# A change to a kernel

A Trainium2 kernel in raw Bass. Each change is traced through the code before it is run; then its result is given, and at the end why.

## The inputs

From the reference program:

~~~python
D_MODEL = 1024
BATCH = 1
SEQ = 256
DEPTH = 2
N_EVEN = (DEPTH + 1) // 2
N_ODD = DEPTH // 2
CONV_WIDTH = 4
NORM_EPS = 1e-6
LRU_WIDTH = D_MODEL
LRU_BLOCKS = 16
LRU_BLOCK = LRU_WIDTH // LRU_BLOCKS
LRU_C = 8.0
SSD_WIDTH = D_MODEL
SSD_HEAD_DIM = 64
SSD_HEADS = SSD_WIDTH // SSD_HEAD_DIM
SSD_GROUPS = 2
SSD_STATE = 128
SSD_CHUNK = 128
SSD_CONV_CH = SSD_WIDTH + 2 * SSD_GROUPS * SSD_STATE
REC_IN = 2 * LRU_WIDTH + SSD_WIDTH + SSD_CONV_CH + SSD_HEADS
REC_OUT = LRU_WIDTH + SSD_WIDTH
ATT_HEADS = 16
ATT_HEAD_DIM = D_MODEL // ATT_HEADS
ATT_WIDTH = ATT_HEADS * ATT_HEAD_DIM
ROPE_DIM = ATT_HEAD_DIM // 4
ROPE_THETA = 500000.0
DILATED_PATTERNS = ((128, 1), (512, 4), (2048, 16))
FFN_HIDDEN = -(-8 * D_MODEL // (3 * 256)) * 256
CHUNK = 64
Q_BLOCK = 128
MLA_HEADS = 8
MLA_Q_LORA = 512
MLA_KV_LORA = 256
MLA_NOPE = 128
MLA_ROPE = 64
MLA_V = 128
MLA_WIDTH = MLA_HEADS * MLA_V
ROPE_BASE = 10000.0
RWKV_HEAD = 64
RWKV_HEADS = D_MODEL // RWKV_HEAD
GLA_HEADS = 4
def setup_inputs(seed=0):
    out = dict(first_inputs(seed))
    for name, value in second_inputs(seed + 1).items():
        if name != "x":
            out[name + "_2"] = value
    return out
def setup_inputs(seed=0):
    import zlib
    import numpy as np
    out = dict(_drawn_inputs(seed))
    spreads = {}
    factors = {'lru_b_r': 8.0,
     'lru_b_i': 8.0,
     'att_norm': 3.026,
     'att_q_norm': 5.515,
     'att_k_norm': 5.918,
     'norm_post_2': 3.047,
     'rwkv_k_a_2': 4.559,
     'rwkv_r_k_2': 4.173}
    for name, (base, spread) in spreads.items():
        noise = np.random.default_rng([zlib.crc32(name.encode()), seed]).standard_normal(out[name].shape)
        drawn = base * np.exp(spread * noise) if base else spread * noise
        out[name] = jnp.asarray(drawn.astype(out[name].dtype))
    for name, factor in factors.items():
        out[name] = (out[name] * factor).astype(out[name].dtype)
    return out
~~~

## The kernel

This version passes the check below. Parts that the changes do not touch are left out, as marked.

~~~python
from contextlib import ExitStack
import numpy as np
import concourse.bass as bass
from concourse import mybir
F32 = mybir.dt.float32
F32R = mybir.dt.float32r
I32 = mybir.dt.int32
ALU = mybir.AluOpType
ACT = mybir.ActivationFunctionType
AX = mybir.AxisListType.X
P = 128
T = 256
TT = T // P
D = 1024
DK = D // P
COLS = 256
EPS = 1e-6
GN_EPS = 64e-5
FFN = 2816
# ... lines 20 to 75 left out
    at, n = {}, 0
    for name, a in parts.items():
        at[name] = (n, n + a.shape[1])
# ... lines 79 to 90 left out
    at, pack, row = {}, 0, 0
# ... lines 92 to 94 left out
        at[name] = (pack, row, n)
# ... lines 96 to 101 left out
IN_AT = {}
# ... lines 103 to 107 left out
    def __init__(self, sem):
        self.sem, self.counts = sem, {}
    def due(self, eng, n=1):
        k = self.counts[id(eng)] = self.counts.get(id(eng), 0) + n
        return k
class Banks:
    def __init__(self, tiles, full, free):
        self.banks, self.filled, self.emptied = list(zip(tiles, full, free)), 0, 0
    def fill(self):
        tile, full, free = self.banks[self.filled % len(self.banks)]
        self.filled += 1
        return tile, free, full.sem
    def empty(self):
        self.emptied += 1
        return self.banks[(self.emptied - 1) % len(self.banks)]
def program(nc, A, out, stop=None):
    with ExitStack() as ctx:
        def sem(name):
            return Count(ctx.enter_context(nc.semaphore(name)))
# ... lines 127 to 129 left out
        COMMON = CONST.shape[1] + PACKS * P + 2 * DK * T + 6 * T + 4 + 56
        common = ctx.enter_context(nc.sbuf_tensor("common", [P, COMMON], F32))
        with nc.sbuf_tensor("arena", [P, AR - COMMON], F32) as arena:
            pass
        KD_ = FFN // P
        UNIT, RAWS, HIGHS = DK * P, 5, 3
        WHOLE = 2 * KD_ * COLS + 2 * 2 * T
        SPLIT_AT, SPLIT = COMMON + WHOLE, 2 * 2 * DK * COLS + 2 * DK * T + 2 * KD_ * T
        psum = [ctx.enter_context(nc.psum_tensor(f"bank{i}", [P, 512], F32))[:, :] for i in range(8)]
# ... lines 139 to 157 left out
        def rounded(*shape, at=None):
# ... lines 159 to 164 left out
            with ExitStack() as room:
                if at > COMMON:
                    room.enter_context(nc.sbuf_tensor(f"below_{views_made[0]}", [P, at - COMMON], F32))
                v = room.enter_context(nc.sbuf_tensor(f"rounded_{views_made[0]}", [P, n], F32R))
            return shaped(v[:, :], shape)
        def apart(at, *shape):
            n = int(np.prod(shape))
            views_made[0] += 1
            with ExitStack() as room:
                room.enter_context(nc.sbuf_tensor(f"below_{views_made[0]}", [P, at - COMMON], F32))
                v = room.enter_context(nc.sbuf_tensor(f"apart_{views_made[0]}", [P, n], F32))
            return shaped(v[:, :], shape)
# ... lines 177 to 182 left out
        ident, ones, ones64, half, tri = (const(n) for n in ("ident", "ones", "ones64", "half", "tri"))
        cols = buf(PACKS * P)
        def col(name, i=0, n=1):
            name, _, l = name.partition("/")
# ... lines 187 to 189 left out
        X = buf(DK, T)
        H = buf(DK, T)
        STAT = buf(4, T)
        biases = buf(4)
# ... lines 194 to 198 left out
        with nc.sbuf_tensor("whole", [P, WHOLE], F32) as whole, nc.sbuf_tensor("parts", [P, SPLIT], F32R) as parts:
# ... lines 200 to 219 left out
        LAST, SUMS, RSTD = buf(16), buf(TT), buf(TT)
# ... lines 221 to 223 left out
        XTOK = spare[:, 0:TT * D].rearrange("p (a b) -> p a b", a=TT)
        XDTE = spare[:, TT * D:TT * D + D]
        BTOK = spare[:, 3 * D:3 * D + 2 * P].rearrange("p (a b) -> p a b", a=2)
# ... lines 227 to 241 stand in the diff
        place[0] = first_base
        Q, K, SQA, RS = (buf(DK, T) for _ in range(4))
        assert place[0] == SPLIT_AT + 4 * slot_floats
# ... lines 245 to 248 left out
        MX, SM = [buf(TT) for _ in range(2)], [buf(TT) for _ in range(4)]
        place[0] = AR - 2 * 3 * D - (PACKS - FIRST_PACKS) * P
        at_modulation = place[0]
        ADA_W, ADA_SUM, PACK2 = buf(2, 3 * D // 2), buf(2, 3 * D // 2), buf(PACKS - FIRST_PACKS, P)
        OUT_HIGHS = [rounded(UNIT, at=at_modulation + 3 * D + 15 + n * UNIT) for n in range(HIGHS)]
        place[0] = at_modulation
# ... lines 255 to 261 stand in the diff
        UNIT_RAW, UNIT_LOW = zip(*[in_place(UNIT) for _ in range(RAWS)])
        assert place[0] == base + WHOLE
# ... lines 264 to 321 left out
        SQT, _, RST = (buf(DK, T) for _ in range(3))
# ... lines 323 to 336 left out
        IU, BQ = ([x.rearrange("p x (k e) c -> p k e x c", e=2) for x in pair] for pair in (INV_UB, KV_UV))
        ZR = BDF
# ... lines 339 to 346 stand in the diff
        unit_used = sem("unit_used")
        layer_high, layer_split, layer_high_again = sem("layer_input_high"), sem("layer_input_split"), sem("layer_input_high_again")
        layer_raw, bonus_sums = sem("layer_input_raw"), sem("bonus_sums")
        vector_step, scalar_step = sem("vector_step_done"), sem("scalar_step_done")
        vbanks = Banks(psum[2:5], [sem(f"full_for_vector_{i}") for i in range(3)],
                       [sem(f"vector_emptied_{i}") for i in range(3)])
        abanks = Banks(psum[5:8], [sem(f"full_for_scalar_{i}") for i in range(3)],
# ... lines 354 to 386 left out
        hidden_ready = sem("hidden_ready")
# ... lines 388 to 419 left out
        rms_ready = sem("rms_ready")
# ... lines 421 to 426 left out
        act_squares = sem("act_squares")
# ... lines 428 to 437 left out
        scaled = sem("scaled")
# ... lines 439 to 445 stand in the diff
        ada_added = [sem("modulation_weights_added_a"), sem("modulation_weights_added_b")]
# ... lines 447 to 450 left out
        pe, dve, act, gp, sp = nc.tensor, nc.vector, nc.scalar, nc.gpsimd, nc.sync
        block = ctx.enter_context(nc.Block())
        def along(c, a, b):
# ... lines 454 to 496 stand in the diff
                self.by_token, self.high, self.per, self.highs = by_token, high, per, highs or UNIT_HIGH
            def through(self, more=0):
                return self.first + self.units - 1 + more
# ... lines 500 to 510 left out
        def load_units(job):
            for i in range(job.units):
                u = job.first + i
                if u >= RAWS:
                    sp.wait_ge(unit_used.sem, u - RAWS + 1)
                for to, frm in job.loads(i, UNIT_RAW[u % RAWS].rearrange("p (k c) -> p k c", k=job.kt)):
                    sp.dma_start(to, frm).then_inc(unit_landed[u % RAWS].sem, 16)
                if u == RAWS - 1:
                    load_rows_and_constants()
        def multiply_units(job, units=None, pieces=None, after=None):
# ... lines 521 to 545 left out
        def multiply_unit(job, i):
# ... lines 547 to 557 left out
            if job.by_token:
                pieces = x[0].shape[1] // job.kt
                at = i % pieces * job.kt
                for n in range(job.width // COLS):
# ... lines 562 to 565 left out
                    for t in range(TT):
                        for k in range(job.kt):
                            for a, b in passes:
                                begins = (at + k, a, b) == (0, 0, 0) and (t == 0 or pieces == 1)
                                ends = at + k == x[0].shape[1] - 1 and (a, b) == passes[-1]
# ... lines 571 to 602 left out
        def take_units(eng, job, step, before=None, only=None):
            for i in range(job.n) if only is None else only:
# ... lines 605 to 608 left out
                step(i, psum[s].rearrange("p (a b) -> p a b", a=2), taken[s].sem, (job.at + i) // 2)
# ... lines 610 to 619 left out
        def two(dst, i, lo=0, n=T):
            if isinstance(i, int):
                return dst[:, 2 * i:2 * i + 2, lo:lo + n]
            return dst[:, bass.ds(i * 2, 2), lo:lo + n]
# ... lines 624 to 627 left out
        def keep(dst, func, lo=0):
            return lambda i, bank, done, rounds: act.activation(two(dst, i, lo), bank, func).then_inc(done, 1)
        def keep_tokens(dst):
            return lambda i, bank, done, rounds: act.activation(tokens(dst, i), bank, ACT.Copy).then_inc(done, 1)
        def add_to_x(i, bank, done, rounds):
            dve.tensor_tensor(two(X, i), bank, two(X, i), ALU.add).then_inc(done, 1)
        def sums_pe(sq, nt, groups=1, ready=squares_ready):
            for g in range(groups):
                bank, free, done = abanks.fill()
                pe.wait_ge(free.sem, free.due(pe))
                for k in range(nt):
                    if k % 2 == 0:
# ... lines 640 to 645 stand in the diff
            return pe.matmul(bank[:, 0:T], ones, sq[:, k + 1, :], start=False, stop=k + 2 == nt)
        def logarithms_act():
            act.preload_act_table_set("natural_log_exp_and_others")
        def rms_act(n, groups=1, row=0, through=None):
            for g in range(row, row + groups):
                bank, full, free = abanks.empty()
                act.wait_ge(full.sem, full.due(act))
                act.activation(STAT[:, g, :], bank[:, 0:T], ACT.Ln, bias=biases[:, 0:1], scale=1.0 / n)\
                   .then_inc(free.sem, 1)
                act.wait_ge(free.sem, free.due(act))
            if through is not None:
                high_act(through)
            act.activation(STAT[:, row:row + groups, :], STAT[:, row:row + groups, :], ACT.Exp, scale=-0.5)\
               .then_inc(rms_ready.sem, 1)
            act.wait_ge(rms_ready.sem, rms_ready.due(act))
# ... lines 661 to 665 left out
        def gained_high_act(k, gain):
            act.activation(H_PARTS[0][:, k, :], X[:, k, :], ACT.Copy, scale=gain(k))\
               .then_inc(first_high.sem, 1)
        def gained_low_v(ks, gain):
            for k in ks:
                dve.wait_ge(first_high.sem, first_high.due(dve))
                dve.scalar_tensor_tensor(H_PARTS[1][:, k, :], X[:, k, :], gain(k), H_PARTS[0][:, k, :].bitcast(F32), ALU.mult, ALU.subtract)\
                   .then_inc(first_split.sem, 1)
        def square_pair_act(i):
            act.activation(two(H, i), two(X, i), ACT.Square)\
               .then_inc(act_squares.sem, 1)
        def stage_parts_act(job, gain, next_highs=None):
# ... lines 678 to 690 left out
        att_gain = lambda k: col("att_norm", k)
# ... lines 692 to 701 left out
        def head_sums_pe(sq, nt, banks, wait=True):
# ... lines 703 to 756 left out
        def unit_columns(w, lo, c=P, k=0):
# ... lines 758 to 762 left out
        def first_proj(w, n, lo, high, rhs=HX):
# ... lines 764 to 769 left out
        rec_oa = Stream(4, 8, MIX[:, 0:DK], unit_columns(A["rec_w_out"][0], 0))
        rec_ob = Stream(4, 8, (DIRECT_HIGH, DIRECT_LOW), unit_columns(A["rec_w_out"][0], 0, P, DK), high="scalar", highs=OUT_HIGHS)
# ... lines 772 to 787 stand in the diff
            w = A["w_in_2"][l]
# ... lines 789 to 798 left out
            def kr_loads(i, slot):
                frm = wv[:, :, IN_AT["kr"]:IN_AT["kr"] + 64]
                return [(slot[:, :, 0:64], frm), (slot[:, :, 64:128], frm)]
            def gv_loads(i, slot):
                lo = IN_AT["gv"] + i // 2 * COLS
# ... lines 804 to 808 left out
            return {
# ... lines 810 to 826 left out
                "go": merge("gla_w_o_2", (OG_HIGH, OG_LOW), "scalar"),
# ... lines 828 to 838 stand in the diff
            at += j.n
# ... lines 840 to 876 left out
        def attend_v(heads, scale, mask, sc, mx, sm, take):
            for i in range(heads + 4):
# ... lines 879 to 889 left out
                if 1 <= i <= heads:
                    dve.wait_ge(probs_ready.sem, probs_ready.due(dve))
                    sums = sm[(i - 1) % 3]
# ... lines 893 to 1078 left out
        def ssd_decays_pe(t, groups):
# ... lines 1080 to 1084 left out
            for h in groups:
                bank, free, done = vbanks.fill()
                pe.wait_ge(free.sem, free.due(pe))
                pe.matmul(bank, ones, flat(ADTRI[:, h:h + 4, :]), start=True, stop=True).then_inc(done, 1)
# ... lines 1089 to 1104 left out
        def ssd_out_pe(t):
            pe.wait_ge(ssd_operand.sem, ssd_operand.due(pe))
            for h in range(0, 16, 4):
                bank, free, done = vbanks.fill()
                pe.wait_ge(free.sem, free.due(pe))
                for n in range(4):
                    e = (h + n) // 2
                    o = bank[:, n * P:n * P + P]
                    last = pe.matmul(o, XTOK[:, t, e * P:e * P + P], SEG[:, h + n, :], start=True, stop=t == 0)
                    if t:
# ... lines 1115 to 1128 stand in the diff
            multiply_units(rec_xb0, pieces=(first_split, 2))
# ... lines 1130 to 1158 left out
            sums_pe(UU[:, 0:4], 4, ready=act_squares)
# ... lines 1160 to 1208 stand in the diff
            bank, free, done = abanks.fill()
            pe.wait_ge(free.sem, free.due(pe))
            sums = flat(ADA_SUM)
# ... lines 1212 to 1214 left out
        def turn_heads_pe(x):
            pe.wait_ge(head_normed.sem, head_normed.due(pe))
            for k in range(0, DK, 2):
                bank, free, done = vbanks.fill()
# ... lines 1219 to 1228 stand in the diff
            modulation_pe(0)
# ... lines 1230 to 1291 left out
        def fill_both(banks):
            pair = [banks.fill() for _ in range(2)]
# ... lines 1294 to 1669 left out
        def rec_v():
# ... lines 1671 to 1735 left out
            dve.wait_ge(rms_ready.sem, rms_ready.due(dve))
# ... lines 1737 to 1745 left out
            take_units(dve, rec_oa, add_to_x, only=range(3, 4))
# ... lines 1747 to 1753 stand in the diff
        def direct_norm_v(k):
# ... lines 1755 to 1761 left out
        def modulate_one_v(l, k, s):
            dve.wait_ge(ada_landed[s].sem, 16 * (l * DK + k + 1))
            if k == 0:
                if s == 0:
                    dve.wait_ge(condition_ready.sem, 1)
                    if l:
                        dve.wait_ge(modulation_summed.sem, l)
                dve.tensor_scalar(ADA_SUM[:, s, :], ADA_W[:, s, :], CA[:, 0:1], None, ALU.mult)\
                   .then_inc(ada_added[s].sem, 1)
            else:
                dve.wait_ge(ada_added[s].sem, l * DK + k)
                dve.scalar_tensor_tensor(ADA_SUM[:, s, :], ADA_W[:, s, :], CA[:, k:k + 1], ADA_SUM[:, s, :],
                    ALU.mult, ALU.add)\
                   .then_inc(ada_added[s].sem, 1)
# ... lines 1776 to 1862 left out
        def ssd_out_v(t):
            here = slice(t * P, t * P + P)
            for k in range(0, DK, 2):
# ... lines 1866 to 1874 left out
                if t:
# ... lines 1876 to 2003 stand in the diff
            dve.wait_ge(head_squares.sem, head_squares.due(dve))
        def scaled_halves_v(job, dst, more, only):
            def step(i, bank, done, rounds):
                dve.tensor_tensor(two(dst, i), bank, over(STAT[:, 0, :], 2, T), ALU.mult).then_inc(done, 1)
# ... lines 2008 to 2030 left out
        def attention_v():
            dve.wait_ge(later_constants.sem, later_constants.due(dve, 16))
            split_v(att_q.first + 3)
            dve.wait_ge(rms_ready.sem, rms_ready.due(dve))
# ... lines 2035 to 2048 left out
            split_v(att_v[1].through())
            rotate_v(K)
# ... lines 2051 to 2057 stand in the diff
            dve.tensor_scalar(k, src, 0.15915494309189535, magic, ALU.mult, ALU.add)\
               .then_inc(vector_step.sem, 1)
# ... lines 2060 to 2098 left out
        def merge_v(job, tmp, more, after=None):
            def step(i, bank, done, rounds):
# ... lines 2101 to 2104 left out
                dve.tensor_tensor(two(M, i), two(M, i), tile, ALU.add).then_inc(merged.sem, 1)
# ... lines 2106 to 2109 left out
        def mla_v(j, l):
# ... lines 2111 to 2119 left out
            more = 5
# ... lines 2121 to 2695 left out
        def rec_act():
# ... lines 2697 to 2792 left out
            for k in range(0, DK, 2):
                act.wait_ge(gated.sem, gated.due(act))
                act.activation(UU[:, k:k + 2, :], XD[:, k:k + 2, :], ACT.Square)\
                   .then_inc(act_squares.sem, 1)
# ... lines 2797 to 2800 left out
            for k in range(0, DK, 2):
                act.wait_ge(direct_normed.sem, direct_normed.due(act, 2))
# ... lines 2803 to 2811 stand in the diff
            act.wait_ge(full.sem, full.due(act))
# ... lines 2813 to 2828 left out
        def head_tokens_act(part, only):
            def step(i, bank, done, rounds):
# ... lines 2831 to 2834 left out
        def att_act():
# ... lines 2836 to 2856 left out
            head_tokens_act(1, range(1))
# ... lines 2858 to 2864 stand in the diff
        def mla_act(j, l):
# ... lines 2866 to 2892 left out
        def rwkv_act(j, l):
            n2 = lambda n: f"{n}_2/{l}"
            act.wait_ge(lora_zeroed.sem, lora_zeroed.due(act))
            act.dma_start(flat(W2)[0:64, 0:D], A["rwkv_w2_2"][l]).then_inc(lora_weights.sem, 16)
            act.dma_start(flat(W2)[64:128, D:2 * D], A["rwkv_a2_2"][l]).then_inc(lora_weights.sem, 16)
# ... lines 2898 to 3157 left out
~~~

## The check

Each version is built for the chip and then run in the instruction-level simulator with its race detector on. The run must end, and the outputs must be finite and agree with the reference within bounds. A version can fail by a data race, a semaphore race, a deadlock, NaN or inf, wrong values, a read of memory that it has not written, or a refusal by the build. The simulator fills memory that was never written with NaN and refuses most reads of bytes that still belong to an earlier tile.

## Change 1, to the kernel above

~~~diff
--- before.py
+++ after.py
@@ -227,15 +227,17 @@
         CBM = spare[:, 3 * D + 2 * P:3 * D + 4 * P].rearrange("p (a b) -> p a b", a=2)
         PREV = spare[:, 3 * D + 4 * P:4 * D + 4 * P].rearrange("p (a b) -> p a b", a=2)
         place[0] = first_base
-        WHOLE_AT, WHOLE_N = UNIT + UNIT // 2, KD_ * P
-        WHOLE_UP, WHOLE_DOWN = ([whole[:, WHOLE_AT + n * WHOLE_N:WHOLE_AT + n * WHOLE_N + k * c].rearrange("p (k c) -> p k c", k=k) for n in range(2)]
-                                for k, c in ((DK, COLS), (KD_, P)))
-        silu_g, hidden = (apart(SPLIT_AT + SPLIT + n * 2 * T, 2, T) for n in range(2))
+        slot_floats = DK * COLS
+        WHOLE_AT = HIGHS * UNIT
+        WHOLE_SLOTS = [whole[:, WHOLE_AT + n * slot_floats:WHOLE_AT + (n + 1) * slot_floats] for n in range(2)]
+        WHOLE_UP = [x.rearrange("p (k g c) -> p k g c", k=DK // 2, g=2) for x in WHOLE_SLOTS]
+        WHOLE_DOWN = [x.rearrange("p (k c) -> p k c", k=2) for x in WHOLE_SLOTS]
+        DOWN_TOK = WHOLE_SLOTS[1].rearrange("p (t d) -> p t d", t=TT)
+        silu_g, hidden = (apart(SPLIT_AT + SPLIT + n * 2 * T, TT, COLS) for n in range(2))
         assert SPLIT_AT + SPLIT + 4 * T <= AR - 2 * 3 * D - (PACKS - FIRST_PACKS) * P
-        slot_floats = DK * COLS
         part_slots = [[parts[:, (2 * s + e) * slot_floats:(2 * s + e + 1) * slot_floats] for e in range(2)] for s in range(2)]
-        UP_W = [[x.rearrange("p (k c) -> p k c", k=DK) for x in pair] for pair in part_slots]
-        DOWN_W = [[x[:, 0:KD_ // 2 * P].rearrange("p (k c) -> p k c", c=P) for x in pair] for pair in part_slots]
+        UP_W = [[x.rearrange("p (k c) -> p k c", k=DK // 2) for x in pair] for pair in part_slots]
+        DOWN_W = [[x.rearrange("p (k c) -> p k c", k=2) for x in pair] for pair in part_slots]
         H_PARTS = [parts[:, (4 + e) * slot_floats:(5 + e) * slot_floats].rearrange("p (k t) -> p k t", t=T) for e in range(2)]
         hidden_at = 6 * slot_floats
         HIDDEN_PARTS = [parts[:, hidden_at + e * KD_ * T:hidden_at + (e + 1) * KD_ * T].rearrange("p (k t) -> p k t", t=T) for e in range(2)]
@@ -255,7 +257,7 @@
         ADTRI, SEG, ECS = (buf(16, P) for _ in range(3))
         assert top_of_recurrent <= AR - 2 * 3 * D - (PACKS - FIRST_PACKS) * P
         place[0] = base
-        assert WHOLE_AT + 2 * WHOLE_N <= HIGHS * UNIT + 2 * DK * T
+        assert WHOLE_AT + 2 * slot_floats <= HIGHS * UNIT + 2 * DK * T
         lent = place[0]
         UNIT_HIGH = [rounded(UNIT) for _ in range(HIGHS)]
         HX = [rounded(DK, T) for _ in range(2)]
@@ -339,8 +341,11 @@
         TMP = [flat(V_)[:, n * 512:n * 512 + 512].rearrange("p (a b) -> p a b", a=2) for n in range(2)]
         TMPG = [flat(GE)[:, n * 512:n * 512 + 512].rearrange("p (a b) -> p a b", a=2) for n in range(2)]
         landed = [sem("weights_landed_a"), sem("weights_landed_b")]
-        product = [sem("half_product_a"), sem("half_product_b")]
-        evicted = [sem("half_evicted_a"), sem("half_evicted_b")]
+        slot_used = [sem("weight_slot_used_a"), sem("weight_slot_used_b")]
+        first_tokens_full = sem("first_tokens_up_full")
+        up_evicted = [sem("up_evicted_first_tokens"), sem("up_evicted_second_tokens")]
+        hidden_turned, down_half_full = sem("hidden_turned"), sem("down_half_full")
+        down_kept, x_added = sem("down_kept"), sem("x_added")
         taken = [sem("half_taken_a"), sem("half_taken_b")]
         unit_landed = [sem(f"unit_landed_{i}") for i in range(RAWS)]
         unit_high, unit_high_s, unit_low = sem("unit_high_by_vector"), sem("unit_high_by_scalar"), sem("unit_low")
@@ -439,7 +444,6 @@
         scales_ready = sem("scales_ready")
         hi_ready = [sem("weights_hi_ready_a"), sem("weights_hi_ready_b")]
         lo_ready = [sem("weights_lo_ready_a"), sem("weights_lo_ready_b")]
-        first_part_used = sem("first_part_used")
         gate_silu, scale_turned = sem("gate_silu"), sem("scale_turned")
         hidden_hi_ready = sem("hidden_hi_ready")
         ada_landed = [sem("modulation_weights_landed_a"), sem("modulation_weights_landed_b")]
@@ -454,43 +458,35 @@
             return c.unsqueeze(2).to_broadcast([P, a, b])
         def over(c, a, b):
             return c.unsqueeze(1).to_broadcast([P, a, b])
-        class Job:
-            def __init__(self, n, loads):
-                self.n, self.loads, self.per = n, loads, 1
+        def up_fill(l, s, j):
+            return l * SLOT_FILLS[s] + j
+        def down_fill(l, u):
+            return l * SLOT_FILLS[u % 2] + UPS + u // 2
+        def landed_fills(s, f):
+            l, at = divmod(f, SLOT_FILLS[s])
+            return 16 * (f + 1 + l * UPS + min(at + 1, UPS))
+        def load_up_half(l, s, j):
+            f = up_fill(l, s, j)
+            if f:
+                sp.wait_ge(lo_ready[s].sem, f)
+            up = A["ffn_w_gate_up"][l].rearrange("(k p) (g n) -> p k g n", p=P, g=2)
+            for g in range(2):
+                sp.dma_start(WHOLE_UP[s][:, :, g, :], up[:, s * 4:s * 4 + 4, g, j * COLS:(j + 1) * COLS]).then_inc(landed[s].sem, 16)
         def load_first_up(l):
             sp.wait_ge(unit_used.sem, last_split[l] + 1)
             for s in range(2):
-                for to, frm in ffn_up[l].loads(s, WHOLE_UP[s]):
-                    sp.dma_start(to, frm).then_inc(landed[s].sem, 16)
+                load_up_half(l, s, 0)
         def load_up(l):
-            job, turns = ffn_up[l], turns_before[l]
-            with sp.Fori(1, UPS) as j:
+            for j in range(1, UPS):
                 for s in range(2):
-                    sp.wait_ge(lo_ready[s].sem, j + turns)
-                    for to, frm in job.loads(j * 2 + s, WHOLE_UP[s]):
-                        sp.dma_start(to, frm).then_inc(landed[s].sem, 16)
+                    load_up_half(l, s, j)
         def load_down(l):
-            job, turns = ffn_down[l], turns_before[l]
-            for q in range(2):
-                sp.wait_ge(lo_ready[q].sem, turns + UPS)
-                for to, frm in job.loads(q, WHOLE_DOWN[q]):
-                    sp.dma_start(to, frm).then_inc(landed[q].sem, 16)
-            with sp.Fori(1, DK // 2) as j:
-                for q in range(2):
-                    sp.wait_ge(lo_ready[1].sem, j * 2 + (turns + UPS + q - 1))
-                    for to, frm in job.loads(j * 2 + q, WHOLE_DOWN[q]):
-                        sp.dma_start(to, frm).then_inc(landed[q].sem, 16)
-        def landed_before(job, s):
-            return 16 * sum(j.per for j in all_jobs if j.at < job.at for i in range(j.n) if (j.at + i) % 2 == s)
+            down = A["ffn_w_down"][l].rearrange("(k p) n -> p k n", p=P)
+            for u in range(UPS):
+                sp.wait_ge(lo_ready[u % 2].sem, down_fill(l, u))
+                sp.dma_start(WHOLE_DOWN[u % 2], down[:, 2 * u:2 * u + 2, :]).then_inc(landed[u % 2].sem, 16)
         def halves(s, job):
             return (job.at + job.n + 1 - s) // 2
-        def column_loads(w, lo, c=COLS, step=COLS):
-            v = w.rearrange("(k p) n -> p k n", p=P)
-            kt = v.shape[1]
-            def loads(i, slot):
-                frm = v[:, :, lo + i * step:lo + i * step + c] if isinstance(i, int) else v[:, :, bass.ds(i * step + lo, c)]
-                return [(slot[:, 0:kt, 0:c], frm)]
-            return loads
         class Stream:
             def __init__(self, n, units, rhs, loads, kt=DK, width=P, by_token=False, high=None, per=1, highs=None):
                 self.n, self.units, self.rhs, self.loads, self.kt, self.width = n, units, rhs, loads, kt, width
@@ -640,6 +636,12 @@
                         pe.wait_ge(ready.sem, ready.due(pe))
                     last = pe.matmul(bank[:, 0:T], ones, sq[:, g * nt + k, :], start=k == 0, stop=k == nt - 1)
                 last.then_inc(done, 1)
+        def token_pair_pe(bank, sq, k):
+            pe.wait_ge(act_squares.sem, act_squares.due(pe))
+            for kk in (k, k + 1):
+                for t in range(TT):
+                    last = pe.matmul(bank[:, t:t + 1], sq[:, kk, t * P:t * P + P], ones[:, 0:1], start=(kk, t) == (0, 0), stop=kk == DK - 1, skip_group_check=True)
+            return last
         def sum_pair_pe(bank, sq, k, nt):
             pe.wait_ge(act_squares.sem, act_squares.due(pe))
             pe.matmul(bank[:, 0:T], ones, sq[:, k, :], start=k == 0, stop=False)
@@ -772,16 +774,8 @@
         att_q, att_k = (first_proj(w_qkv, 4, n * D, "scalar", H_PARTS) for n in range(2))
         att_v = [Stream(2, 4, H_PARTS, token_columns(w_qkv, 2 * D + n * 512), kt=4, width=COLS, high="scalar", by_token=True) for n in range(2)]
         att_out = Stream(4, 8, O, unit_columns(A["att_w_out"][0], 0))
-        def ffn_loads(l):
-            up = A["ffn_w_gate_up"][l].rearrange("(k p) n -> p k n", p=P)
-            def loads(i, slot):
-                lo = 0 if slot is WHOLE_UP[0] else FFN - COLS // 2
-                return [(slot[:, 0:DK, :], up[:, :, bass.ds(i * (COLS // 2) + lo, COLS)])]
-            return loads
-        ffn_up = [Job(2 * FFN // COLS, ffn_loads(l)) for l in range(2)]
-        ffn_down = [Job(DK, column_loads(A["ffn_w_down"][l], 0, P, P)) for l in range(2)]
         UPS = KD_ // 2
-        turns_before = [l * (UPS + DK) for l in range(2)]
+        SLOT_FILLS = [UPS + (UPS + 1) // 2, UPS + UPS // 2]
         stages = [[rec_xb0, rec_xb1, rec_x, rec_dt, rec_gate, rec_za, rec_zb, rec_oa, rec_ob], [att_q, att_k, *att_v, att_out]]
         stage_out = [rec_ob, att_out]
         def second_jobs(l):
@@ -828,11 +822,6 @@
                 "out": merge("w_out_2", (M_HIGH, M_LOW), "scalar"),
             }
         second = [second_jobs(l) for l in range(2)]
-        at = 0
-        all_jobs = [ffn_up[0], ffn_down[0], ffn_up[1], ffn_down[1]]
-        for j in all_jobs:
-            j.at = at
-            at += j.n
         at, job_of = 0, []
         for j in [*stages[0], *stages[1]] + [j for l in range(2) for j in second[l].values()]:
             j.at, j.first = at, len(job_of)
@@ -1115,14 +1104,16 @@
                         last = pe.matmul(o, PREV[:, e // 4, (e % 4) * P:(e % 4) * P + P], ECS[:, h + n, :], start=False, stop=True)
                 last.then_inc(done, 1)
         def out_and_squares_pe(job, sq, pieces=None):
-            bank, done = out_but_last_squares_pe(job, sq, pieces)
-            sum_pair_pe(bank, sq, DK - 2, DK).then_inc(done, 1)
-        def out_but_last_squares_pe(job, sq, pieces=None, begun=False, summed_at=(2, 4, 6)):
+            def feature_pair(bank, sq, k):
+                return sum_pair_pe(bank, sq, k, DK)
+            bank, done = out_but_last_squares_pe(job, sq, pieces, sum_pair=feature_pair)
+            feature_pair(bank, sq, DK - 2).then_inc(done, 1)
+        def out_but_last_squares_pe(job, sq, pieces=None, begun=False, summed_at=(2, 4, 6), sum_pair=token_pair_pe):
             bank, free, done = abanks.fill()
             pe.wait_ge(free.sem, free.due(pe))
             def sum_before_last(i):
                 if i in summed_at:
-                    sum_pair_pe(bank, sq, 2 * summed_at.index(i), DK)
+                    sum_pair(bank, sq, 2 * summed_at.index(i))
             multiply_units(job, range(2, job.units) if begun else None, pieces, sum_before_last)
             return bank, done
         def rec_pe():
@@ -1160,49 +1151,89 @@
             sums_pe(UU[:, 4:8], 4, ready=act_squares)
             multiply_units(rec_oa, range(6, 8))
             return out_but_last_squares_pe(rec_ob, H, (direct_split, 1), summed_at=(3, 5, 7))
-        def three_passes(bank, weights, m, n, x, start, stop):
-            for k in range(n):
-                w_hi, w_lo = (w[:, k, m] for w in weights)
-                x_hi, x_lo = (e[:, k, :] for e in x)
-                pe.matmul(bank, w_hi, x_hi, start=start and k == 0, stop=False)
-                pe.matmul(bank, w_hi, x_lo, start=False, stop=False)
-                last = pe.matmul(bank, w_lo, x_hi, start=False, stop=stop and k == n - 1)
+        PASSES = ((0, 0), (0, 1), (1, 0))
+        turned_banks = []
+        def up_products_pe(s, t, ks=range(DK // 2)):
+            for k in ks:
+                for a, b in PASSES:
+                    last = pe.matmul(psum[t], H_PARTS[a][:, 4 * s + k, t * P:t * P + P], UP_W[s][b][:, k, :],
+                                     start=(s, k, a, b) == (0, 0, 0, 0), stop=(s, k, a) == (1, 3, 1))
             return last
+        def turn_hidden_pe(l, j):
+            for t in range(TT):
+                pe.wait_ge(up_evicted[t].sem, l * UPS + j + 1)
+            bank, free, _ = vbanks.fill()
+            turned_banks.append(bank)
+            pe.wait_ge(free.sem, free.due(pe))
+            for m in range(2):
+                for t in range(TT):
+                    last = pe.transpose(bank[:, m * T + t * P:m * T + t * P + P], hidden[:, t, m * P:m * P + P], ident)
+            last.then_inc(hidden_turned.sem, 1)
+        def down_products_pe(u, bank, t, cs, ends=False):
+            for kk in range(2):
+                k = 2 * u + kk
+                for a, b in PASSES:
+                    for c in cs:
+                        last = pe.matmul(bank[t][c], HIDDEN_PARTS[a][:, k, t * P:t * P + P], DOWN_W[u % 2][b][:, kk, c * 512:c * 512 + 512],
+                                         start=(k, a, b) == (0, 0, 0), stop=ends and kk == 1 and a == 1)
+            return last
+        def turn_down_pe(c):
+            for i in range(2):
+                bank, free, done = vbanks.fill()
+                pe.wait_ge(free.sem, free.due(pe))
+                for n in range(2):
+                    for t in range(TT):
+                        at = c * 512 + (2 * i + n) * P
+                        last = pe.transpose(bank[:, n * T + t * P:n * T + t * P + P], DOWN_TOK[:, t, at:at + P], ident)
+                last.then_inc(done, 1)
         def ffn_pe(l, sums, summed):
-            up, down, turns = ffn_up[l].at // 2, ffn_down[l].at // 2, turns_before[l]
-            pe.wait_ge(lo_ready[0].sem, turns + 1)
+            for s in range(2):
+                pe.wait_ge(lo_ready[s].sem, up_fill(l, s, 0) + 1)
             pe.wait_ge(taken[0].sem, halves(0, stage_out[l]))
             for k in range(0, DK, 2):
                 pe.wait_ge(first_split.sem, first_split.due(pe, 2))
-                for m in range(2):
-                    for a, b in ((0, 0), (0, 1), (1, 0)):
-                        for kk in (k, k + 1):
-                            last = pe.matmul(psum[0][:, m * T:m * T + T], UP_W[0][a][:, kk, m * P:m * P + P], H_PARTS[b][:, kk, :],
-                                             start=(m, kk, a, b) == (0, 0, 0, 0), stop=kk == DK - 1 and a == 1, skip_group_check=True)
-            last.then_inc(product[0].sem, 1)
-            sum_pair_pe(sums, H, DK - 2, DK).then_inc(summed, 1)
-            def up_half(s, j):
-                pe.wait_ge(lo_ready[s].sem, j + (turns + 1))
-                for m in range(2):
-                    last = three_passes(psum[s][:, m * T:m * T + T], UP_W[s], slice(m * P, m * P + P), DK, H_PARTS, True, True)
-                last.then_inc(product[s].sem, 1)
+                last = up_products_pe(k // 4, 0, (k % 4, k % 4 + 1))
+            last.then_inc(first_tokens_full.sem, 1)
+            token_pair_pe(sums, H, DK - 2).then_inc(summed, 1)
             pe.wait_ge(taken[1].sem, halves(1, stage_out[l]))
-            up_half(1, 0)
-            with pe.Fori(1, UPS) as j:
-                for s in range(2):
-                    pe.wait_ge(evicted[s].sem, j + up)
-                    up_half(s, j)
-            with pe.Fori(0, DK // 2) as j:
-                for q in range(2):
-                    pe.wait_ge(hidden_ready.sem, UPS * l + (UPS + 1) // 2)
-                    pe.wait_ge(evicted[q].sem, j + down)
-                    pe.wait_ge(lo_ready[0].sem, j * 2 + (turns + UPS + q + 1))
-                    three_passes(psum[q][:, 0:T], DOWN_W[0], slice(0, P), UPS, [x[:, 0:UPS] for x in HIDDEN_PARTS], True, False)\
-                        .then_inc(first_part_used.sem, 1)
-                    pe.wait_ge(hidden_ready.sem, UPS * (l + 1))
-                    pe.wait_ge(lo_ready[1].sem, j * 2 + (turns + UPS + q + 1))
-                    three_passes(psum[q][:, 0:T], DOWN_W[1], slice(0, P), UPS, [x[:, UPS:] for x in HIDDEN_PARTS], False, True)\
-                        .then_inc(product[q].sem, 1)
+            for s in range(2):
+                up_products_pe(s, 1).then_inc(slot_used[s].sem, 1)
+            for j in range(1, UPS):
+                pe.wait_ge(lo_ready[0].sem, up_fill(l, 0, j) + 1)
+                pe.wait_ge(up_evicted[0].sem, l * UPS + j)
+                up_products_pe(0, 0)
+                turn_hidden_pe(l, j - 1)
+                pe.wait_ge(up_evicted[1].sem, l * UPS + j)
+                up_products_pe(0, 1).then_inc(slot_used[0].sem, 1)
+                pe.wait_ge(lo_ready[1].sem, up_fill(l, 1, j) + 1)
+                up_products_pe(1, 0).then_inc(first_tokens_full.sem, 1)
+                up_products_pe(1, 1).then_inc(slot_used[1].sem, 1)
+            upper = [abanks.fill() for _ in range(TT)]
+            for _, free, _ in upper:
+                pe.wait_ge(free.sem, free.due(pe))
+            bank = [[psum[t], upper[t][0]] for t in range(TT)]
+            for u in range(UPS - 1):
+                pe.wait_ge(lo_ready[u % 2].sem, down_fill(l, u) + 1)
+                pe.wait_ge(hidden_ready.sem, l * UPS + u + 1)
+                for t in range(TT):
+                    if u == 0:
+                        pe.wait_ge(up_evicted[t].sem, (l + 1) * UPS)
+                    last = down_products_pe(u, bank, t, range(2))
+                    if (u, t) == (0, 1):
+                        turn_hidden_pe(l, UPS - 1)
+                last.then_inc(slot_used[u % 2].sem, 1)
+            u = UPS - 1
+            pe.wait_ge(lo_ready[u % 2].sem, down_fill(l, u) + 1)
+            pe.wait_ge(hidden_ready.sem, l * UPS + u + 1)
+            for t in range(TT):
+                down_products_pe(u, bank, t, (0,), True).then_inc(down_half_full.sem, 1)
+            down_products_pe(u, bank, 0, (1,), True).then_inc(upper[0][2], 1)
+            pe.wait_ge(down_kept.sem, 4 * l + 2)
+            turn_down_pe(0)
+            last = down_products_pe(u, bank, 1, (1,), True)
+            last.then_inc(upper[1][2], 1)
+            pe.wait_ge(down_kept.sem, 4 * l + 4)
+            turn_down_pe(1)
         def modulation_pe(l):
             for s in range(2):
                 pe.wait_ge(ada_added[s].sem, (l + 1) * DK)
@@ -1219,10 +1250,8 @@
                 pe.wait_ge(free.sem, free.due(pe))
                 pe.matmul(bank, const("att_rot"), flat(x[:, k:k + 2, :]), start=True, stop=True).then_inc(done, 1)
         def att_pe():
-            pe.wait_ge(evicted[0].sem, (ffn_down[0].at + DK) // 2)
             first_units_by_pieces(att_q, first_split, 2)
             sums_pe(H, DK, ready=act_squares)
-            pe.wait_ge(evicted[1].sem, (ffn_down[0].at + DK) // 2)
             multiply_units(att_q, range(2, 8))
             pe.wait_ge(scale_turned.sem, scale_turned.due(pe))
             turn_pe([STAT[:, 0, t * P:t * P + P] for t in range(TT)], abanks)
@@ -1747,7 +1776,7 @@
             split_v(rec_ob.first + 3)
             for i in range(rec_ob.n):
                 if i in (1, 2):
-                    up_low_v(0, i - 1, 0)
+                    low_fill_v(i - 1, 0)
                 take_units(dve, rec_ob, add_to_x, only=[i])
                 gained_low_v((2 * i, 2 * i + 1), ffn_gain(0))
                 split_v(min(rec_ob.first + 2 * i + 5, rec_ob.through()))
@@ -1876,128 +1905,119 @@
                     dve.tensor_tensor(XD[:, k:k + 2, :], XD[:, k:k + 2, :], Z[:, k:k + 2, :], ALU.mult)\
                        .then_inc(gated.sem, 1)
                     dve.wait_ge(gated.sem, gated.due(dve))
-        def up_low_v(l, s, turn):
-            dve.wait_ge(hi_ready[s].sem, turn + (turns_before[l] + 1))
-            dve.tensor_tensor(UP_W[s][1], WHOLE_UP[s], UP_W[s][0].bitcast(F32), ALU.subtract)\
+        def low_fill_v(s, f):
+            dve.wait_ge(hi_ready[s].sem, f + 1)
+            dve.tensor_tensor(part_slots[s][1], WHOLE_SLOTS[s], part_slots[s][0].bitcast(F32), ALU.subtract)\
                .then_inc(lo_ready[s].sem, 1)
         def ffn_v(l):
-            up, down, turns = ffn_up[l].at // 2, ffn_down[l].at // 2, turns_before[l]
-            def down_low_part(j, q, h):
-                dve.wait_ge(hi_ready[h].sem, j * 2 + (turns + UPS + q + 1))
-                dve.tensor_tensor(DOWN_W[h][1], WHOLE_DOWN[q][:, h * UPS:h * UPS + UPS, :], DOWN_W[h][0].bitcast(F32), ALU.subtract)\
-                   .then_inc(lo_ready[h].sem, 1)
-            def up_turn(j, more):
-                dve.wait_ge(product[0].sem, j + (up + 1))
-                dve.tensor_tensor(silu_g, psum[0].rearrange("p (a b) -> p a b", a=2), over(STAT[:, 0, :], 2, T), ALU.mult)\
-                   .then_inc(evicted[0].sem, 1)
-                if more:
-                    up_low_v(l, 0, j + 1)
-                else:
-                    down_low_part(0, 0, 0)
-                dve.wait_ge(product[1].sem, j + (up + 1))
-                dve.wait_ge(gate_silu.sem, gate_silu.due(dve))
-                dve.tensor_tensor(hidden, psum[1].rearrange("p (a b) -> p a b", a=2), silu_g, ALU.mult)\
-                   .then_inc(evicted[1].sem, 1)
-                dve.wait_ge(evicted[1].sem, j + (up + 1))
-                dve.tensor_tensor(hidden, hidden, over(STAT[:, 0, :], 2, T), ALU.mult)\
-                   .then_inc(vector_step.sem, 1)
-                dve.wait_ge(vector_step.sem, vector_step.due(dve))
-                dve.tensor_copy(two(HIDDEN_PARTS[0], j), hidden)\
-                   .then_inc(hidden_hi_ready.sem, 1)
-                dve.wait_ge(hidden_hi_ready.sem, j + (UPS * l + 1))
-                dve.tensor_tensor(two(HIDDEN_PARTS[1], j), hidden, two(HIDDEN_PARTS[0], j).bitcast(F32), ALU.subtract)\
-                   .then_inc(hidden_ready.sem, 1)
-                dve.wait_ge(hidden_ready.sem, j + (UPS * l + 1))
-                if more:
-                    up_low_v(l, 1, j + 1)
-                else:
-                    down_low_part(0, 0, 1)
+            def next_fill(s, j):
+                low_fill_v(s, up_fill(l, s, j + 1) if j < UPS - 1 else down_fill(l, s))
+            def gate_tokens(t, j):
+                dve.wait_ge(gate_silu.sem, 2 * (l * UPS + j) + t + 1)
+                dve.scalar_tensor_tensor(hidden[:, t, :], psum[t][:, COLS:], RSTD[:, t:t + 1], silu_g[:, t, :], ALU.mult, ALU.mult)\
+                   .then_inc(up_evicted[t].sem, 1)
+            def hidden_low(j):
+                bank, _, free = vbanks.empty()
+                dve.wait_ge(hidden_hi_ready.sem, l * UPS + j + 1)
+                dve.tensor_tensor(two(HIDDEN_PARTS[1], j), bank.rearrange("p (a b) -> p a b", a=2), two(HIDDEN_PARTS[0], j).bitcast(F32), ALU.subtract)\
+                   .then_inc(free.sem, 1)
+                dve.wait_ge(free.sem, free.due(dve))
+                dve.nop().then_inc(hidden_ready.sem, 1)
             dve.wait_ge(rms_ready.sem, rms_ready.due(dve))
             for j in range(UPS):
-                up_turn(j, j < UPS - 1)
+                next_fill(0, j)
+                gate_tokens(0, j)
+                gate_tokens(1, j)
+                next_fill(1, j)
+                hidden_low(j)
                 modulate_one_v(l, j // 2, j % 2)
-            def down_low_parts(j, q):
-                for h in range(2):
-                    down_low_part(j, q, h)
-            def down_add(j, q):
-                dve.wait_ge(product[q].sem, j + (down + 1))
-                tile = X[:, 2 * j + q, :] if isinstance(j, int) else X[:, bass.ds(j * 2 + q, 1), :].rearrange("p a b -> p (a b)")
-                dve.tensor_tensor(tile, psum[q][:, 0:T], tile, ALU.add)\
-                   .then_inc(evicted[q].sem, 1)
-            def next_input(j):
+            for u in range(2, UPS):
+                low_fill_v(u % 2, down_fill(l, u))
+                if UPS + u - 2 < 2 * DK:
+                    modulate_one_v(l, (UPS + u - 2) // 2, (UPS + u - 2) % 2)
+            def add_pair(i):
+                bank, full, free = vbanks.empty()
+                dve.wait_ge(full.sem, full.due(dve))
+                dve.tensor_tensor(two(X, i), bank.rearrange("p (a b) -> p a b", a=2), two(X, i), ALU.add)\
+                   .then_inc(free.sem, 1)
+                dve.wait_ge(free.sem, free.due(dve))
+                dve.nop().then_inc(x_added.sem, 1)
+            def next_input(i):
                 if l == 0:
-                    gained_low_v((2 * j, 2 * j + 1), att_gain)
-            for j in range(DK // 2 - 1):
-                down_low_parts(j, 1)
-                down_add(j, 0)
-                modulate_one_v(l, (UPS + 2 * j) // 2, (UPS + 2 * j) % 2)
-                if j:
-                    next_input(j - 1)
-                down_low_parts(j + 1, 0)
-                down_add(j, 1)
-                if UPS + 2 * j + 1 < 2 * DK:
-                    modulate_one_v(l, (UPS + 2 * j + 1) // 2, (UPS + 2 * j + 1) % 2)
-            down_low_parts(DK // 2 - 1, 1)
-            down_add(DK // 2 - 1, 0)
-            next_input(DK // 2 - 2)
+                    gained_low_v((2 * i, 2 * i + 1), att_gain)
             split_v((att_q, second[0]["cq"])[l].first + 1)
-            down_add(DK // 2 - 1, 1)
-            next_input(DK // 2 - 1)
-        def up_high_act(l, s, turn):
-            act.wait_ge(landed[s].sem, turn * 16 + (landed_before(ffn_up[l], s) + 16))
-            if turn:
-                act.wait_ge(product[s].sem, turn + ffn_up[l].at // 2)
-            act.activation(UP_W[s][0], WHOLE_UP[s], ACT.Copy)\
+            add_pair(0)
+            add_pair(1)
+            next_input(0)
+            next_input(1)
+            add_pair(2)
+            add_pair(3)
+            next_input(2)
+            next_input(3)
+        def high_fill_act(s, f):
+            act.wait_ge(landed[s].sem, landed_fills(s, f))
+            if f:
+                act.wait_ge(slot_used[s].sem, f)
+            act.activation(part_slots[s][0], WHOLE_SLOTS[s], ACT.Copy)\
                .then_inc(hi_ready[s].sem, 1)
+        def token_rms_act(n):
+            bank, full, free = abanks.empty()
+            act.wait_ge(full.sem, full.due(act))
+            act.activation(RSTD, bank[:, 0:TT], ACT.Ln, bias=biases[:, 0:1], scale=1.0 / n)\
+               .then_inc(free.sem, 1)
+            act.wait_ge(free.sem, free.due(act))
+            act.activation(RSTD, RSTD, ACT.Exp, scale=-0.5)\
+               .then_inc(rms_ready.sem, 1)
+            act.wait_ge(rms_ready.sem, rms_ready.due(act))
         def ffn_act(l):
-            up, down, turns = ffn_up[l].at // 2, ffn_down[l].at // 2, turns_before[l]
-            rms_act(D)
-            def up_turn(j, more):
-                if more:
-                    up_high_act(l, 0, j + 1)
-                else:
-                    act.wait_ge(landed[0].sem, landed_before(ffn_down[l], 0) + 16)
-                    down_high_part(0, 0, 0)
-                act.wait_ge(evicted[0].sem, j + (up + 1))
-                act.activation(silu_g, silu_g, ACT.Silu)\
+            def next_fill(s, j):
+                high_fill_act(s, up_fill(l, s, j + 1) if j < UPS - 1 else down_fill(l, s))
+            def gate_tokens(t):
+                act.activation(silu_g[:, t, :], psum[t][:, 0:COLS], ACT.Silu, scale=RSTD[:, t:t + 1])\
                    .then_inc(gate_silu.sem, 1)
-                if more:
-                    up_high_act(l, 1, j + 1)
-                else:
-                    down_high_part(0, 0, 1)
-            def down_high_part(j, q, h):
-                if j == q == 0:
-                    act.wait_ge(product[h].sem, up + UPS)
-                elif h == 0:
-                    act.wait_ge(first_part_used.sem, j * 2 + (DK * l + q))
-                elif q == 1:
-                    act.wait_ge(product[0].sem, j + (down + 1))
-                else:
-                    act.wait_ge(product[1].sem, j + down)
-                act.activation(DOWN_W[h][0], WHOLE_DOWN[q][:, h * UPS:h * UPS + UPS, :], ACT.Copy)\
-                   .then_inc(hi_ready[h].sem, 1)
-            def down_high_parts(j, q):
-                act.wait_ge(landed[q].sem, j * 16 + (landed_before(ffn_down[l], q) + 16))
-                for h in range(2):
-                    down_high_part(j, q, h)
-            def next_input(i):
-                for q in range(2):
-                    act.wait_ge(evicted[q].sem, i + (down + 1))
-                    if l == 0:
-                        gained_high_act(2 * i + q, att_gain)
-                square_pair_act(i)
+            def hidden_high(j):
+                act.wait_ge(hidden_turned.sem, l * UPS + j + 1)
+                act.activation(two(HIDDEN_PARTS[0], j), turned_banks[l * UPS + j].rearrange("p (a b) -> p a b", a=2), ACT.Copy)\
+                   .then_inc(hidden_hi_ready.sem, 1)
+            token_rms_act(D)
             for j in range(UPS):
-                up_turn(j, j < UPS - 1)
+                next_fill(0, j)
+                act.wait_ge(first_tokens_full.sem, l * UPS + j + 1)
+                gate_tokens(0)
+                act.wait_ge(slot_used[1].sem, up_fill(l, 1, j) + 1)
+                gate_tokens(1)
+                next_fill(1, j)
+                hidden_high(j)
             logarithms_act()
-            down_high_parts(0, 1)
-            for j in range(1, DK // 2):
-                down_high_parts(j, 0)
-                next_input(j - 1)
-                down_high_parts(j, 1)
-            act.wait_ge(lo_ready[1].sem, turns + UPS + DK - 1)
+            for u in range(2, UPS):
+                high_fill_act(u % 2, down_fill(l, u))
+            def keep_down(t, c, bank):
+                act.activation(DOWN_TOK[:, t, c * 512:c * 512 + 512], bank, ACT.Copy)\
+                   .then_inc(down_kept.sem, 1)
+            def next_high(i):
+                act.wait_ge(x_added.sem, 4 * l + i + 1)
+                if l == 0:
+                    for k in (2 * i, 2 * i + 1):
+                        gained_high_act(k, att_gain)
             if l == 0:
                 high_act(att_q.first + 1)
-            next_input(DK // 2 - 1)
+            for t in range(TT):
+                act.wait_ge(down_half_full.sem, 2 * l + t + 1)
+                keep_down(t, 0, psum[t])
+            upper = [abanks.empty() for _ in range(TT)]
+            for t in range(TT):
+                bank, full, free = upper[t]
+                act.wait_ge(full.sem, full.due(act))
+                keep_down(t, 1, bank)
+                act.wait_ge(down_kept.sem, 4 * l + 3 + t)
+                act.nop().then_inc(free.sem, 1)
+                free.due(act)
+                if t == 0:
+                    next_high(0)
+            square_pair_act(0)
+            for i in range(1, 4):
+                next_high(i)
+                square_pair_act(i)
         def square_heads_v(x, sq):
             dve.tensor_tensor(sq, x, x, ALU.mult)\
                .then_inc(head_squares.sem, 1)
@@ -2051,7 +2071,7 @@
             dve.nop().then_inc(keys_ready.sem, 1)
             attend_pairs_v()
             for s in range(2):
-                up_low_v(1, s, 0)
+                low_fill_v(s, up_fill(1, s, 0))
             stage_parts_v(att_out, ffn_gain(1))
         def reduce_angle_v(src, dst, k, tmp):
             magic = float(3 << 22)
@@ -2803,9 +2823,9 @@
                 act.activation(DIRECT_HIGH[:, k:k + 2, :], XD[:, k:k + 2, :], ACT.Copy)\
                    .then_inc(direct_high.sem, 1)
             high_act(rec_ob.first + 2)
-            up_high_act(0, 0, 0)
+            high_fill_act(0, 0)
             high_act(rec_ob.first + 3)
-            up_high_act(0, 1, 0)
+            high_fill_act(1, 0)
             stage_parts_act(rec_ob, ffn_gain(0), lambda i: high_act(min(rec_ob.first + 2 * i + 5, rec_ob.through())))
         def modulation_act(l):
             bank, full, free = abanks.empty()
@@ -2858,7 +2878,7 @@
             act.wait_ge(head_normed.sem, head_normed.due(act))
             attend_pairs_act()
             for s in range(2):
-                up_high_act(1, s, 0)
+                high_fill_act(s, up_fill(1, s, 0))
             stage_parts_act(att_out, ffn_gain(1))
         def keep_one(dst):
             return lambda i, bank, done, rounds: act.activation(dst, bank[0:dst.shape[0], 0, :], ACT.Copy).then_inc(done, 1)
~~~

### Trace

1. Hunks in order.
 - Layout: two `WHOLE_SLOTS` of 2048 floats at `HIGHS * UNIT`; `DOWN_TOK` is slot 1; `UP_W`, `DOWN_W`, `silu_g`, `hidden` are reshaped.
 - Assert on `WHOLE_AT`.
 - Semaphores: `product`, `evicted`, `first_part_used` go; `slot_used`, `first_tokens_full`, `up_evicted`, `hidden_turned`, `down_half_full`, `down_kept`, `x_added` come.
 - `Job` goes; `up_fill`, `down_fill`, `landed_fills` and new SP loads come.
 - `token_pair_pe` sums squares per token; `SLOT_FILLS` comes; the `at` numbering of `all_jobs` goes; `sum_pair` is a parameter.
 - `ffn_pe` is rewritten with tokens on partitions: psum[0:2], two `abanks` for the down upper halves, `vbanks` for transposes.
 - `att_pe` loses two `evicted` waits.
 - `low_fill_v`, `ffn_v`, `high_fill_act`, `token_rms_act`, `ffn_act` are new; `RSTD` is used in the FFN.
 - The callers in `rec_v`, `rec_act`, `attention_v` and `att_act` change names.

2. Layout sizes. `UNIT` is 1024, so the slots cover floats 3072 to 7168 after the base of `whole`; the assert gives 7168 <= 3072 + 4096. The old slots covered 1536 to 7168, so the new range is a subset. `WHOLE_UP` is 4 x 2 x 256 = 2048 and `WHOLE_DOWN` is 2 x 1024 = 2048. Both fit a `part_slots` entry, so shapes close.

3. Fill counts. `KD_` is 22, `UPS` is 11, `SLOT_FILLS` is [17, 16]. Do the DMA counts match? An up fill makes two increments of 16, a down fill one. `landed_fills(0, 0)` = 32, (0, 10) = 352, (0, 11) = 368, and (0, 17) = 16 * (18 + 11 + 1) = 480, which is 448 for layer 0 plus 32. Each new load waits `lo_ready[s]` at the previous fill's value, and that subtract follows the wait for the previous full count. Fills therefore do not mix on a semaphore.

4. Token sums. `start=(kk, t) == (0, 0)` clears the bank's bits; the Trainium skill's PSUM page says a later matmul without the first flag overwrites where the bit is clear, so column 1 starts clean and both columns then accumulate. `out_and_squares_pe` passes `feature_pair`, so other norms keep the feature form.

5. Up phase, layer 0. At j=0 PE fills psum[0] and raises `first_tokens_full` to 1, then psum[1], giving `slot_used` [1, 1]. ACT reads psum[0] after `first_tokens_full` 1 and psum[1] after `slot_used[1]` 1. DVE waits `gate_silu` 1 and 2, reads the same banks, raises `up_evicted`. At j=1 PE waits `up_evicted[0]` 1 before restarting psum[0], and `up_evicted[1]` 1 before psum[1]. ACT's read precedes DVE's through `gate_silu`, so no bank is shared in time.
 Could `hidden` be overwritten before its transpose? DVE's `gate_tokens(0, 1)` follows `hidden_low(0)`, which waits `hidden_hi_ready`, which ACT raises after `hidden_turned`. That is closed.

6. Operands. `scalar_tensor_tensor` reads one PSUM tensor, psum[t], with `silu_g` in SBUF; `hidden_low` likewise has one PSUM input. The maths holds: SiLU with scale `RSTD`, times up times `RSTD`. `RSTD`'s address stands in lines left out, so its overlap with the split parts is not decided here. Likewise whether other DVE users of `vbanks` call `free.due(dve)`, and whether the PE program is traced before ACT reads `turned_banks`.

7. Down phase, layer 0. At j=10 the next fills are number 11 in each slot; `slot_used` is [11, 11] after the up products. PE's u=0 waits `lo_ready[0]` 12 and `hidden_ready` 1, then `turn_hidden_pe(l, 10)` lets ACT and DVE finish the last pair. The loop `for u in range(UPS - 1)` runs u = 0..9 and increments `slot_used[u % 2]`: slot 0 at u = 0, 2, 4, 6, 8 and slot 1 at u = 1, 3, 5, 7, 9. Fill 16 of slot 0 (u=10) waits `slot_used[0]` 16 = 11 + 5, met by u=8. Layer 0's fills therefore all proceed.

8. Tail of layer 0, u=10. The increments are `down_half_full` twice, `upper[0][2]` once and `last.then_inc(upper[1][2], 1)`. None is on `slot_used[0]`. ACT's `keep_down` overwrites slot 1 of `whole` after `down_half_full`; PE had waited `lo_ready[1]` for u=9 before that, so the last subtract from slot 1 is done. `down_kept` 2 and 4 gate `turn_down_pe`. `add_pair` and `next_high` follow through the `vbanks` full counts and `x_added`; no cycle is seen. The removed `evicted` waits of `att_pe` are covered because PE waited `down_kept` 4, after ACT read psum[0] and psum[1].

9. Does the missing increment matter for layer 1? The totals of layer 0 are `slot_used[0]` = 11 + 5 = 16 and `slot_used[1]` = 11 + 5 = 16. Slot 1 had 16 fills, so it matches. Slot 0 had 17 fills.
 `att_act` calls `high_fill_act(s, up_fill(1, s, 0))`. For s=0, f = 1 * 17 + 0 = 17, and the code does `if f: act.wait_ge(slot_used[s].sem, f)`, that is `slot_used[0]` >= 17. The semaphore is new, and the diff shows all its increments: two places for the j=0 and j>=1 up products and one in the u loop. The seventeenth would be `up_products_pe(0, 1)` of layer 1.

10. Can PE reach that increment? In `ffn_pe(1)` PE first waits `lo_ready[0]` >= 18. That comes from `low_fill_v(0, 17)`, which waits `hi_ready[0]` >= 18, which is incremented by the very activation behind ACT's wait. ACT also stands before `stage_parts_act(att_out, ...)`, so that staging never runs either. ACT waits on PE, PE on DVE, DVE on ACT. The values are fixed counts, so every schedule meets this.

11. Weighing. Layer 0 traces clean on the printed lines, with three hidden points (step 6) that could only fail earlier if those lines are unfavourable. The certain fault is slot 0's seventeenth use, never counted, met when attention hands over to the second FFN. The forecast is a stop with ACT waiting for `slot_used[0]` at 17 while it stays at 16.

Verdict before the run: it deadlocks (chance of passing: 3 in 100).

### Result

The version deadlocked.

~~~text
DeadlockException: Deadlock detected!
simulate(): machine quiescent with 34 timeline(s) still parked — deadlock:
  core 0 I-15498: parked on SemWait { wait: SyncWait { sync_type: semaphore, id: 239, ant_name: Some("weights_hi_ready_a"), wait_mode: sem_ge_imm, wait_value: Some(18), wait_reg: None }, receive_overhead_ns: 7 }
  core 0 I-19259: parked on SemWait { wait: SyncWait { sync_type: semaphore, id: 102, ant_name: Some("weight_slot_used_a"), wait_mode: sem_ge_imm, wait_value: Some(17), wait_reg: None }, receive_overhead_ns: 8 }
[cut]
~~~

## Trying a fix

Steps 8 to 10 found it: `weight_slot_used_a` awaited at 17 is ACT's fill 17, `weights_hi_ready_a` at 18 the subtract behind it; the list is cut. The repair tried here counts slot 0's final use once its last product finishes; PE's `down_kept` wait proves that.

~~~diff
--- before.py
+++ after.py
@@ -1234,4 +1234,5 @@
             last.then_inc(upper[1][2], 1)
             pe.wait_ge(down_kept.sem, 4 * l + 4)
+            pe.nop().then_inc(slot_used[u % 2].sem, 1)
             turn_down_pe(1)
         def modulation_pe(l):
~~~

Each layer now adds 17 to `slot_used[0]` and 16 to `slot_used[1]`, equal to `SLOT_FILLS`. The nop cannot run early: `down_kept` at 4 follows ACT's wait for the full bank, which the last product raises. The seventeenth increment also follows ACT's wait for 16, through `lo_ready[0]`. Layer 1 now runs for the first time and could show a fault hidden so far, but its printed counts agree, so a pass is likely. Chance of passing: 88 in 100.

The patched version passed the check.

The run confirms that all 17 slot 0 uses of layer 0 are now counted and that the second FFN completes in the simulator; the patched version was not run on a chip. The patch cures the fault. Its release waits for ACT's last `keep_down`, but ACT makes that copy before fill 17 anyway, so the patch adds no order between the two. Slot 1's last use, u = 9, is counted in the loop and needs no mending.

## Why change 1 failed

The rule comes from the code's own counts: a wait must not exceed the increments that can come before it. The last use, `u = UPS - 1`, stands outside the loop, so its products never reach the loop's `last.then_inc(slot_used[u % 2].sem, 1)`, and nothing in the tail raises `slot_used[0]` in its place.

Before the change, `up_high_act(1, s, 0)` had turn 0, so `if turn:` skipped its wait on `product`. The layer's first fill relied on the order through the FFN's end, where ACT's `next_input` waits for `evicted` after the last products. The new fill number runs on across layers, so the same fill is now held by a count.

A chip would hang too (not run): the Trainium skill's page on hangs lists unsatisfiable semaphore waits as a cause.

The trace in hindsight. Steps 9 and 10 decided it, and both hold.

Step 1 is false where it calls `ffn_v` and `ffn_act` new: both stood before the change, which rewrites them.

Step 3 is false in "Each new load waits `lo_ready[s]`": `load_up_half` has `if f:`, so layer 0's fill 0 has no such wait, only that on `unit_used` in `load_first_up`. The numbers 32, 352, 368 and 480 recount correctly.

Step 6 left three doubts on lines left out: the overlap of `RSTD`, the `free.due(dve)` of other `vbanks` users, and tracing order for `turned_banks`. The patched version shares those lines and passed, so in the simulator none of them fails the check.

To carry over. Where a wait's count runs on from one phase to the next, count the increments that can come before that wait, per slot and over the whole earlier phase, and compare the sum with the value awaited. A trip that stands outside its loop, as the last one does here, must be counted too.
